# A change to a kernel

A Trainium2 kernel in Tile for eight cores. Each change is traced through the code before it is run; then its result is given, and at the end why.

## The inputs

From the reference program:

~~~python
D_MODEL = 1024
BATCH = 1
SEQ = 512
DEPTH = 1
ATT_HEADS = 8
ATT_HEAD_DIM = 128
KV_LATENT = 256
IDX_HEADS = 8
IDX_DIM = 64
TOPK_MAX = 256
Q_BLOCK = 128
ATT_SCALE = ATT_HEAD_DIM ** -0.5
INDEX_SCALE = (IDX_HEADS ** -0.5) * (IDX_DIM ** -0.5)
DN_HEADS = 8
DN_DK = 128
DN_DV = 128
CONV_WIDTH = 4
CHUNK = 64
N_GROUPS = 4
EXPERTS_PER_GROUP = 8
N_EXPERTS = N_GROUPS * EXPERTS_PER_GROUP
EXPERT_TOPK = 2
EXPERT_FF = 512
MOE_BLOCK = 128
LN_EPS = 1e-5
RMS_EPS = 1e-6
ATT_Q_COLS = ATT_HEADS * ATT_HEAD_DIM
IDX_Q_COLS = IDX_HEADS * IDX_DIM
DN_QK_COLS = DN_HEADS * DN_DK
DN_V_COLS = DN_HEADS * DN_DV
CONV_CH = 2 * DN_QK_COLS + DN_V_COLS
COL_SIZES = (ATT_Q_COLS, KV_LATENT, IDX_Q_COLS, IDX_DIM, IDX_HEADS,
             CONV_CH, DN_HEADS, DN_HEADS, DN_V_COLS, 2 * D_MODEL)
N_IN = sum(COL_SIZES)
SPLITS = tuple(int(v) for v in np.cumsum(COL_SIZES)[:-1])
kernel_name = 'hybrid_dsa_gated_deltanet_hier_moe'
_drawn_inputs = setup_float32
def setup_float32(seed: int = 0) -> dict:
    key = jax.random.key(0)
    ks = jax.random.split(key, 24)
    f32 = jnp.float32
    L, D = DEPTH, D_MODEL
    beta = (8.0 * DEPTH) ** -0.25
    def nrm(k, shape, scale):
        return jax.random.normal(k, shape, f32) * scale
    dt = jnp.exp(jax.random.uniform(ks[10], (L, DN_HEADS), f32, math.log(1e-3), math.log(1e-1)))
    return {
        'x': nrm(ks[0], (BATCH, SEQ, D), 1.0),
        'c': nrm(ks[1], (BATCH, D), 1.0),
        'w_ada': nrm(ks[2], (L, D, 6 * D), 0.1 * D ** -0.5),
        'b_ada': nrm(ks[3], (L, 6 * D), 0.01),
        'w_in': nrm(ks[4], (L, D, N_IN), D ** -0.5),
        'kv_norm_g': 1.0 + nrm(ks[5], (L, KV_LATENT), 0.02),
        'w_uk': nrm(ks[6], (L, ATT_HEADS, KV_LATENT, ATT_HEAD_DIM), KV_LATENT ** -0.5),
        'w_uv': nrm(ks[7], (L, ATT_HEADS, KV_LATENT, ATT_HEAD_DIM), KV_LATENT ** -0.5),
        'conv_w': nrm(ks[8], (L, CONV_WIDTH, CONV_CH), CONV_WIDTH ** -0.5),
        'a_log': jnp.log(jax.random.uniform(ks[9], (L, DN_HEADS), f32, 1.0, 16.0)),
        'dt_bias': dt + jnp.log(-jnp.expm1(-dt)),
        'dn_norm_g': 1.0 + nrm(ks[11], (L, DN_DV), 0.02),
        'w_br_att': nrm(ks[12], (L, ATT_Q_COLS, D), ATT_Q_COLS ** -0.5),
        'w_br_dn': nrm(ks[13], (L, DN_V_COLS, D), DN_V_COLS ** -0.5),
        'w_out': nrm(ks[14], (L, D, D), beta * D ** -0.5),
        'w_route_grp': nrm(ks[15], (L, D, N_GROUPS), D ** -0.5),
        'w_route_exp': nrm(ks[16], (L, D, N_EXPERTS), D ** -0.5),
        'w_gate': nrm(ks[17], (L, N_EXPERTS, D, EXPERT_FF), D ** -0.5),
        'w_up': nrm(ks[18], (L, N_EXPERTS, D, EXPERT_FF), D ** -0.5),
        'w_down': nrm(ks[19], (L, N_EXPERTS, EXPERT_FF, D), beta * EXPERT_FF ** -0.5),
        'ln_g': 1.0 + nrm(ks[20], (L, 2, D), 0.02),
        'ln_b': nrm(ks[21], (L, 2, D), 0.02),
    }
def setup_float32(seed=0):
    import zlib
    import numpy as np
    out = dict(_drawn_inputs(seed))
    spreads = {}
    factors = {'b_ada': 3.471, 'kv_norm_g': 8.0, 'dn_norm_g': 28.463}
    for name, (base, spread) in spreads.items():
        noise = np.random.default_rng([zlib.crc32(name.encode()), seed]).standard_normal(out[name].shape)
        drawn = base * np.exp(spread * noise) if base else spread * noise
        out[name] = jnp.asarray(drawn.astype(out[name].dtype))
    for name, factor in factors.items():
        out[name] = (out[name] * factor).astype(out[name].dtype)
    return out
def setup_inputs():
    return {k: jnp.asarray(v).astype(jnp.bfloat16) for k, v in setup_float32(0).items()}
~~~

## The kernel

This version passes the check below. Parts that the changes do not touch are left out, as marked.

~~~python
# ... lines 1 to 3 stand in the diff
f32 = mybir.dt.float32
bf16 = mybir.dt.bfloat16
f16 = mybir.dt.float16
i32 = mybir.dt.int32
A = mybir.ActivationFunctionType
O = mybir.AluOpType
G8 = [list(range(8))]
NEG = -1e30
ALPHA = 2.0 ** 0.25
LN_EPS = 1e-5
RMS_EPS = 1e-6
ATT_SCALE = 128.0 ** -0.5
IDX_SCALE = (8.0 ** -0.5) * (64.0 ** -0.5)
C_QA, C_KV, C_QI, C_KI, C_WI, C_Q, C_K, C_V, C_A, C_B, C_Z, C_G = (
    0, 1024, 1280, 1792, 1856, 1864, 2888, 3912, 4936, 4944, 4952, 5976)
CAP = 64
# ... lines 20 to 28 left out
def _consts():
# ... lines 30 to 33 left out
    pair = (p[:, None] % 64 == p[None, :] % 64).astype(np.float16)
# ... lines 35 to 40 left out
    iota = np.tile(np.arange(CAP, dtype=np.float16)[None], (128, 1))
# ... lines 42 to 47 left out
def kernel(tc, ins, outs):
    nc = tc.nc
    dbg = getattr(tc, "_dbg", None)
    pid = nc.partition_id()
    V, S, P, T = nc.vector, nc.scalar, nc.gpsimd, nc.tensor
    w_in = ins["w_in"][0]
    K = _consts()
    def kp(ap):
        return ap.rearrange("(k p) f -> p k f", p=128)
    with tc.sbuf_pool(name="sb", bufs=1) as cp, tc.psum_pool(name="ps", bufs=8) as pp:
        def PS(dt=f32):
            return pp.tile([128, 512] if dt == f32 else [128, 1024], dt, tag="ps", name="ps")
        def W(name):
            return cp.tile([128, 4096], bf16, name=name, tag="W", bufs=12)
        def F(name, shape=(128, 512)):
            return cp.tile(list(shape), f32, name=name, tag="F", bufs=7)
        def H(name, shape=(128, 512), dt=f16):
            return cp.tile(list(shape), dt, name=name, tag="H", bufs=18)
        def H2(name, shape, dt=f16):
            return cp.tile(list(shape), dt, name=name, tag="H2", bufs=6)
        def B8(name, shape, dt=f16):
            return cp.tile(list(shape), dt, name=name, tag="B8", bufs=2)
        def B4(name, shape, dt=f16):
            return cp.tile(list(shape), dt, name=name, tag="B4", bufs=3)
        def C(name, shape, dt=f32, **kw):
            return cp.tile(list(shape), dt, name=name, **kw)
        def act(out, in_, func, **kw):
            return S.activation(out, in_, func, **kw)
        def v4(ap):
            return ap.rearrange("p (a b) -> p a b", b=128)
# ... lines 78 to 80 left out
        def LD(out, in_):
            i = nc.sync.dma_start(out=out, in_=in_).ins
            if len(loads) >= 4:
                tc.add_manual_dep(i, loads[-4].name, DEP, reason="few loads in flight")
            loads.append(i)
        rowb = C("rowb", [64, 128], bf16)
        rows = C("rows", [64, 128], bf16)
        V.memset(rowb[:], 0.0)
        V.memset(rows[:], 0.0)
        ident = C("ident", [128, 128], f16)
        identb = C("identb", [128, 128], bf16)
        ccol = C("ccol", [128, 1], bf16)
        nc.scalar.dma_start(out=ident[:], in_=nc.inline_tensor(K["ident"], name="c_ident")[:, :])
# ... lines 94 to 104 left out
        for i in range(4):
            LD(out=x_sb[:, i], in_=x_src[:, i])
        rd = nc.gpsimd.dma_start
        rd(out=sm[:, 0:1], in_=ins["a_log"][0, bass.ds(pid, 1)].partition_broadcast(128))
        rd(out=sm[:, 1:2], in_=ins["dt_bias"][0, bass.ds(pid, 1)].partition_broadcast(128))
        for j in range(3):
            rd(out=rows[6 + 4 * j:10 + 4 * j, :], in_=ins["conv_w"][0][:, bass.ds(pid * 128 + 1024 * j, 128)])
        rd(out=rows[18:20, :], in_=ins["kv_norm_g"][0].rearrange("(k p) -> k p", p=128))
# ... lines 113 to 118 stand in the diff
            for j in range(2):
                k0 = 4 * i + 2 * j
                LD(out=t[:, 2 * j:2 * j + 2], in_=kp(w_in[:, C_QI:C_QI + 584])[:, k0:k0 + 2])
# ... lines 122 to 130 stand in the diff
        def ld_dn(j, c0):
            LD(out=wdn[:, :, 128 * j:128 * j + 128], in_=kp(w_in[:, bass.ds(pid * 128 + c0, 128)]))
        ld_dn(1, C_K)
        wkv = wt0[:, 2048:4096].rearrange("p (k f) -> p k f", k=8)
        LD(out=wkv, in_=kp(w_in[:, C_KV:C_KV + 256]))
        ld_dn(0, C_Q)
        wada2 = W("wada2")
# ... lines 138 to 141 left out
        dmask = C("dmask", [128, 128], bf16)
# ... lines 143 to 146 left out
        nc.gpsimd.dma_start(out=dmask[:], in_=nc.inline_tensor(K["dmask"], name="c_dmask")[:, :])
        wqa = []
# ... lines 149 to 153 left out
        wqa = [wqa[k // 4][:, k % 4] for k in range(8)]
# ... lines 155 to 172 left out
        LD(out=wrt[:, :, 0:4], in_=kp(ins["w_route_grp"][0]))
        LD(out=wrt[:, :, 4:36], in_=kp(ins["w_route_exp"][0]))
# ... lines 175 to 202 left out
        ones16 = C("ones16", [128, 128], f16)
# ... lines 204 to 211 left out
        V.scalar_tensor_tensor(out=tc1[:], in0=tch[:], scalar=1.0, in1=cf[:], op0=O.add, op1=O.mult)
        cond = C("cond", [128, 1], f16)
        V.tensor_scalar(out=cond[:], in0=tc1[:], scalar1=0.5, scalar2=None, op0=O.mult)
        def modpart(w, n, nm):
            mps = PS()
            for m in range(n):
                T.matmul(mps[:, m:m + 1], w[:, 128 * m:128 * m + 128], cond[:, 0:1], start=True, stop=True)
            modm = C("modm" + nm, [128, n])
            V.tensor_copy(modm[:], mps[:, 0:n])
            moda = C("moda" + nm, [128, 8, n])
            with tc.collective(replica_groups=G8, shared_outs=[moda[:]], sems=1, stream="mod" + nm) as cc:
                cc.remote_dma_broadcast_einops(moda[:], modm[:], remote_sem=cc.sems[0], repeat="R p f -> S p R f")
                cc.wait_inc(cc.sems[0], 16, acquire=[moda[:]])
            return moda
# ... lines 226 to 232 left out
        for t in range(4):
# ... lines 234 to 240 left out
            else:
                act(dst, src, A.Copy)
            if t == 1:
                bps = PS(bf16)
                T.transpose(bps[:, 0:64], rowb[:, :], identb[0:64, 0:64])
                bcol = C("bcol", [128, 48])
                V.tensor_copy(bcol[:], bps[:, 0:48])
                for o in (8, 32):
# ... lines 249 to 260 stand in the diff
        def bc(ap, n=64):
            return ap.unsqueeze(2).broadcast_to([128, 8, n])
        def bc4(ap, h, n=64):
            return ap[:, 4 * h:4 * h + 4].unsqueeze(2).broadcast_to([128, 4, n])
        wk32 = F("wk32", (128, 8, 64))
        wkhl = H2("wkhl", [128, 8, 2, 64])
        hof = F("hof", (128, 8, 64))
# ... lines 268 to 273 left out
        V.tensor_tensor(out=wab2[:], in0=wab[:], in1=bc(sc1, 2), op=O.mult)
        V.tensor_tensor(out=shl[:, :, 1], in0=sh1, in1=shl[:, :, 0], op=O.subtract)
# ... lines 276 to 293 left out
        with tc.issue_after(shi):
            smf = C("smf", [128, 2])
            V.tensor_copy(smf[:], sm[:])
            eal = C("eal", [128, 1])
            act(eal[:], smf[:, 0:1], A.Exp)
        av = C("av", [128, 4])
        V.tensor_scalar(out=av[:], in0=ab[:, 0:8:2], scalar1=smf[:, 1:2], scalar2=None, op0=O.add)
        ax = C("ax", [128, 4])
        V.tensor_scalar(out=ax[:], in0=av[:], scalar1=-1.0, scalar2=None, op0=O.mult)
        V.tensor_tensor(out=ax[:], in0=ax[:], in1=av[:], op=O.min)
        ex = C("ex", [128, 4])
# ... lines 305 to 308 left out
        V.tensor_scalar(out=beta[:], in0=tb[:], scalar1=1.0, scalar2=0.5, op0=O.add, op1=O.mult)
# ... lines 310 to 315 left out
        for h in range(2):
            hs = slice(4 * h, 4 * h + 4)
            V.tensor_tensor(out=wk32[:, hs], in0=wA2[h], in1=bc4(sc1, h), op=O.mult)
            act(wkhl[:, hs, 0], wk32[:, hs], A.Copy)
            V.tensor_tensor(out=hlo[:, hs], in0=hof[:, hs], in1=hhi[:, hs], op=O.subtract)
            V.tensor_tensor(out=wkhl[:, hs, 1], in0=wk32[:, hs], in1=wkhl[:, hs, 0], op=O.subtract)
        for k in (0, 2, 3, 4):
# ... lines 323 to 337 stand in the diff
            for hl in (hhi, hlo):
                for g_ in range(2):
                    sl = slice(64 * g_, 64 * g_ + 64)
                    fl = dict(start=k == 0 and hl is hhi, stop=k == 7 and hl is hlo, skip_group_check=True)
                    T.matmul(qtok[sl, 0:256], hl[:, k], wA[k][:, 256 * g_:256 * g_ + 256], **fl)
        kps = PS()
# ... lines 344 to 349 stand in the diff
        kb2 = C("kb2", [64, 2])
        V.tensor_copy(kb2[:], kbp[0:64, 0:2])
        V.tensor_tensor(out=kb[0:64, :], in0=kb2[:, 0:1], in1=kb2[:, 1:2], op=O.add)
        qh = cp.tile([128, 4, 64], f16, name="qh", tag="HH", bufs=16)
        ql_ = cp.tile([128, 4, 64], f16, name="ql_", tag="HH", bufs=16)
        act(qh[:].rearrange("p a b -> p (a b)"), qtok[:, 0:256], A.Copy)
        V.tensor_tensor(out=ql_[:].rearrange("p a b -> p (a b)"), in0=qtok[:, 0:256],
                        in1=qh[:].rearrange("p a b -> p (a b)"), op=O.subtract)
# ... lines 358 to 374 left out
        act(kh[:], kps[:], A.Identity, bias=kb[:, 0:1])
        V.scalar_tensor_tensor(out=kl[:], in0=kps[:], scalar=kb[:, 0:1], in1=kh[:], op0=O.add, op1=O.subtract)
        for g_ in range(2):
            sl = slice(64 * g_, 64 * g_ + 64)
            for k in range(8):
                for hl in (hhi, hlo):
                    T.matmul(wps[sl, 0:4], hl[:, k], wA[k][:, 576 + 4 * g_:580 + 4 * g_],
                             start=k == 0 and hl is hhi, stop=k == 7 and hl is hlo)
# ... lines 383 to 431 stand in the diff
        sq = H("sq")
        act(sq[:], kT[:], A.Square)
        wk_ = F("wk_", (128, 256))
        for g_ in range(2):
            sl = slice(64 * g_, 64 * g_ + 64)
            V.tensor_tensor(out=wk_[sl], in0=sps[sl, 256 * g_:256 * g_ + 256], in1=cb[sl, 256 * g_:256 * g_ + 256],
                            op=O.add)
# ... lines 439 to 455 stand in the diff
                T.matmul(gps[:, 128 * n:128 * n + 128], ghl[:, i, n:n + 1].broadcast_to([128, 128]), tri16,
                         start=i == 0, stop=i == 1)
# ... lines 458 to 481 stand in the diff
        V.reciprocal(bkk[:], rs8[:])
# ... lines 483 to 501 stand in the diff
        zg = H("zg", (128, 4, 128))
        def zmm(i):
            ps = PS()
            for n in (0, 1):
                for k in range(8):
                    T.matmul(ps[:, 128 * n:128 * n + 128], hT[:, k, 128 * (2 * i + n):128 * (2 * i + n) + 128],
                             wdn[:, k, 384:512], start=k == 0, stop=k == 7)
            tz = F("tz", (128, 256))
# ... lines 510 to 516 stand in the diff
            return cp.tile([128, 2, 128], f16, name=name, tag="HH", bufs=16)
        def f2(t):
            return t[:].rearrange("p a b -> p (a b)")
# ... lines 520 to 532 stand in the diff
                        T.transpose(xp[:, 128 * n:128 * n + 128], z[:, n], ident[:])
                    x_ = HH(f"X{hf}")
                    act(f2(x_), xp[:, 0:256], A.Copy)
                    Xc[hf] = x_
        csq = F("csq", (64, 256))
        css = C("css", [64, 1])
        act(csq[:], ckp[0:64, 0:256], A.Square, accum_out=css[:])
        cms = C("cms", [64, 1])
        V.tensor_scalar(out=cms[:], in0=css[:], scalar1=1.0 / 256, scalar2=RMS_EPS, op0=O.mult, op1=O.add)
        crs = C("crs", [64, 1])
# ... lines 543 to 548 stand in the diff
        with tc.collective(replica_groups=G8, shared_outs=[ck[:]], sems=1, stream="ckv") as cc:
            cc.remote_dma_broadcast_einops(ck[:], cko[:], remote_sem=cc.sems[0],
                                           repeat="R (a b) f -> S (R a) b f", sizes={"a": 16, "b": 4})
            cc.wait_inc(cc.sems[0], 16, acquire=[ck[:]])
        with tc.issue_after(lti):
            eGr = H("eGr")
            act(eGr[:], gps[:], A.Exp)
# ... lines 556 to 561 left out
            etl = C("etl", [128, 4])
            act(etl[:], tl[:], A.Exp)
            dgl = C("dgl", [128, 2, 128], f16)
            for n in range(1, 3):
                P.tensor_scalar(out=dgl[:, n - 1], in0=ident[:], scalar1=gl[:, n:n + 1], scalar2=0.0, op0=O.mult,
                                op1=O.add)
            rk = C("rk", [128, 4])
            P.tensor_tensor(out=rk[:], in0=rs8[:], in1=mhalf[:, 0:4], op=O.pow)
            bke = C("bke", [128, 4])
            V.tensor_tensor(out=bke[:], in0=bkk[:], in1=eG[:], op=O.mult)
# ... lines 572 to 587 stand in the diff
            for hh in range(4):
                for c in range(2):
                    o = (hh * 2 + c) * 128
                    T.transpose(ps[:, o:o + 128], wuk[:, 4 * h2 + hh, c], identb[:])
            act(wukT[:, 4 * h2:4 * h2 + 4], ps[:, :], A.Copy)
        gsc = C("gsc", [128, 2])
        V.tensor_scalar(out=gsc[:], in0=col[:, 18:20], scalar1=ATT_SCALE, scalar2=None, op0=O.mult)
        ckT = H2("ckT", [128, 2, 512])
        def mk_ckT():
            ctp = PS(f16)
            for c in range(2):
                for t in range(4):
                    T.transpose(ctp[:, 512 * c + 128 * t:512 * c + 128 * t + 128], ck[:, t, 128 * c:128 * c + 128],
                                ident[:])
            act(ckT[:].rearrange("p a b -> p (a b)"), ctp[:, :], A.Copy)
        def mk_ql(c):
            if c == 0:
                box["ql"] = H2("ql", [128, 2, 512])
            ps = PS()
            for h in range(8):
                T.matmul(ps[:, 64 * h:64 * h + 64], wukT[:, h, c], box["qa"][:, h], start=True, stop=True)
            act(box["ql"][:, c], ps[:], A.Copy, scale=gsc[:, c:c + 1])
        def gate(j, i):
            if j == 0 and i == 0:
                box["gts"] = H2("gts", [128, 8, 2, 64])
            ps = PS()
            for k in range(8):
                T.matmul(ps[:, 0:256], wgt[:, k, 128 * j:128 * j + 128], hT[:, k, 256 * i:256 * i + 256],
                         start=k == 0, stop=k == 7)
            tg = F("tg", (128, 256))
# ... lines 618 to 631 stand in the diff
            tb2 = C("tb2", [64, 128])
            V.tensor_copy(tb2[:], top[64:128, :])
            mn = C("mn", [64, 128])
            V.tensor_tensor(out=mn[:, 0:127], in0=top[0:64, 0:127], in1=tb2[:, 126::-1], op=O.min)
            V.tensor_tensor(out=mn[:, 127:128], in0=top[0:64, 127:128], in1=tb2[:, 127:128], op=O.max)
            thr = C("thr", [128, 1])
            V.reduce_max(thr[0:64, :], mn[:], axis=mybir.AxisListType.X)
            V.tensor_copy(thr[64:128, :], thr[0:64, :])
            def kperm(t):
                return t[:].rearrange("p (a b) -> p b a", b=4)
            bv = bia[:].rearrange("p (b a) -> p b a", b=4)
            V.tensor_scalar(out=bv, in0=kperm(isc), scalar1=thr[:, 0:1], scalar2=NEG, op0=O.is_lt, op1=O.mult)
            V.tensor_tensor(out=bv, in0=bv, in1=kperm(cb), op=O.add)
# ... lines 645 to 647 left out
        def att_s(j):
# ... lines 649 to 666 left out
        def att_p(j):
            pr, dg = at[j]["pr"], at[j]["dg"]
            ptp = PS()
            for b in range(4):
                T.matmul(ptp[:, 128 * b:128 * b + 128], pr[:, 128 * b:128 * b + 128], dg[:], start=True, stop=True)
            pT = H("pT")
            V.tensor_copy(pT[:], ptp[:])
            at[j]["pT"] = pT
        def att_o(j):
# ... lines 676 to 682 left out
            act(olT[:, 0, js], ol[:, 0:128], A.Copy, scale=col[:, 18:19])
            V.tensor_scalar(out=olT[:, 1, js], in0=ol[:, 128:256], scalar1=col[:, 19:20], scalar2=None, op0=O.mult)
        def att_y():
            yps = PS()
            for h in range(8):
                for c in range(2):
# ... lines 689 to 695 stand in the diff
                p1 = PS()
                for n in range(2):
                    T.matmul(p1[:, 128 * n:128 * n + 128], bl[hf][l][:, n], Xc[hf][:, n], start=True, stop=True)
# ... lines 699 to 716 stand in the diff
                    T.matmul(p2[:, 0:256], ident[:], f2(Xc[hf]), start=True, stop=False, skip_group_check=True)
                    for n in range(2):
                        T.matmul(p2[:, 128 * n:128 * n + 128], Zc[hf][:, n], Pm[hf][:, n], start=False,
                                 stop=True, skip_group_check=True)
                    xn = HH(f"X{hf}")
                    act(f2(xn), p2[:, 0:256], A.Copy)
                p3 = PS()
# ... lines 724 to 763 stand in the diff
        for hf in range(2):
            for n in range(2):
                m = 2 * hf + n
                ns = slice(128 * m, 128 * m + 128)
                T.matmul(ups[:, ns], Zc[hf][:, n], vti[:, m], start=m == 0, stop=m == 0, skip_group_check=True)
                if m > 0:
                    T.matmul(wtp[:, ns], kti[:, m], Zc[hf][:, n], start=True, stop=True)
# ... lines 771 to 776 left out
        def scan(n):
            ns = slice(128 * n, 128 * n + 128)
            y = cp.tile([128, 128], f16, name="yv", bufs=2)
            S16 = sc["S"]
            if n > 0:
                T.matmul(ups[:, ns], WT[:, n], S16[:], start=False, stop=True, skip_group_check=True)
            act(y[:], ups[:, ns], A.Copy)
            if n > 0:
                T.matmul(ops_[:, ns], qTe[:, ns], S16[:], start=True, stop=False, skip_group_check=True)
            if n < 3:
                sp2 = PS()
                if n > 0:
                    T.matmul(sp2[:, 0:128], dgl[:, n - 1], S16[:], start=True, stop=False)
                T.matmul(sp2[:, 0:128], ktl[:, n], y[:], start=n == 0, stop=True)
                Sn = cp.tile([128, 128], f16, name="S16", bufs=2)
                act(Sn[:], sp2[:, 0:128], A.Copy)
                sc["S"] = Sn
            T.matmul(ops_[:, ns], qkT[:, n], y[:], start=n == 0, stop=True, skip_group_check=True)
        oss = C("oss", [128, 4])
        orr = C("orr", [128, 4])
        on = H("on", (128, 4, 128))
# ... lines 798 to 805 stand in the diff
        att_p(0)
        scan(2)
        osq_(1)
        att_s(2)
        scan(3)
        osq_(2)
        osq_(3)
        V.scalar_tensor_tensor(out=oss[:], in0=oss[:], scalar=1.0 / 128, in1=qe[:], op0=O.mult, op1=O.add)
        P.tensor_tensor(out=orr[:], in0=oss[:], in1=mhalf[:, 0:4], op=O.pow)
        att_o(0)
        att_p(1)
        att_s(3)
        att_o(1)
        fil()
        otp = PS(f16)
        for n in range(4):
            V.scalar_tensor_tensor(out=on[:, n], in0=ops_[:, 128 * n:128 * n + 128], scalar=orr[:, n:n + 1],
                                   in1=zg[:, n], op0=O.mult, op1=O.mult)
            T.transpose(otp[:, 128 * n:128 * n + 128], on[:, n], ident[:])
        gh = C("gh", [128, 1])
        V.tensor_scalar(out=gh[:], in0=col[:, 20:21], scalar1=0.5, scalar2=None, op0=O.mult)
        ydn = H("ydn")
        act(ydn[:], otp[:, 0:512], A.Copy, scale=gh[:, 0:1])
        yda = H("yda", (128, 8, 64))
# ... lines 830 to 832 left out
            cc.wait_inc(cc.sems[0], 16, acquire=[yda[:]])
        att_p(2)
# ... lines 835 to 841 stand in the diff
            cc.remote_dma_broadcast_einops(gta[:].rearrange("p r j f -> p r (j f)"),
                                           box["gts"][:].rearrange("p s j f -> p s (j f)"),
# ... lines 844 to 847 left out
        V.tensor_tensor(out=G2[:], in0=col[:, 21:29], in1=s2p, op=O.mult)
        B2 = C("B2", [128, 8])
        V.tensor_tensor(out=B2[:], in0=col[:, 29:37], in1=s2p, op=O.mult)
        V.tensor_tensor(out=B2[:], in0=B2[:], in1=sh2, op=O.add)
        grow = []
        for i, gv in enumerate((gt1, gt2)):
            gp = C(f"gp{i}", [128, 8])
            V.tensor_scalar(out=gp[:], in0=gv, scalar1=1.0, scalar2=None, op0=O.add)
            dgv = H2(f"dgv{i}", [128, 8, 128])
            P.tensor_tensor(out=dgv[:], in0=ident[:].unsqueeze(1).broadcast_to([128, 8, 128]), in1=bc(gp[:], 128),
                            op=O.mult)
            ps = PS()
            for t in range(4):
                for h in range(2):
                    T.matmul(ps[64 * h:64 * h + 64, 128 * t:128 * t + 128], ones16[:, 0:64], dgv[:, 4 * h + t],
                             start=True, stop=True)
            gr = C(f"grow{i}", [128, 512], f32)
            act(gr[:], ps[:], A.Copy)
            grow.append(gr)
        xa = C("xa", [128, 512])
        P.tensor_scalar(out=xa[:], in0=xts[:], scalar1=ALPHA, scalar2=0.0, op0=O.mult, op1=O.add)
        wr2 = C("wr2", [128, 8, 36], f16)
        V.tensor_tensor(out=wr2[:], in0=wrt[:], in1=bc(G2[:], 36), op=O.mult)
        B2r = H("B2r", (128, 8, 64))
# ... lines 872 to 892 left out
        V.tensor_tensor(out=m2[:], in0=r3(brd), in1=gta[:, :, 1, :], op=O.mult)
        bra = proj64(wbr[1], yat)
        m1 = F("m1", (128, 8, 64))
        V.tensor_tensor(out=m1[:], in0=r3(bra), in1=gta[:, :, 0, :], op=O.mult)
        mg = H("mg", (128, 8, 64))
        V.tensor_tensor(out=mg[:], in0=m1[:], in1=m2[:], op=O.add)
# ... lines 899 to 923 left out
        V.tensor_tensor(out=yg[:], in0=yo[:], in1=grow[0][:], op=O.mult)
# ... lines 925 to 941 left out
        V.tensor_tensor(out=lgt[:], in0=rps[0:64, 0:36], in1=rbias[:], op=O.add)
# ... lines 943 to 945 left out
        V.tensor_scalar(out=goh[:], in0=lgt[:, 0:4], scalar1=gm[:, 0:1], scalar2=NEG, op0=O.is_lt, op1=O.mult)
        ngm = C("ngm", [64, 1])
        V.tensor_scalar(out=ngm[:], in0=gm[:], scalar1=-1.0, scalar2=None, op0=O.mult)
        lem = C("lem", [64, 4, 8])
        V.tensor_tensor(out=lem[:], in0=lgt[:, 4:36].rearrange("p (a b) -> p a b", a=4),
                        in1=goh[:].unsqueeze(2).broadcast_to([64, 4, 8]), op=O.add)
# ... lines 952 to 958 left out
        V.tensor_scalar(out=nt1[:], in0=t8[:, 0:1], scalar1=-1.0, scalar2=None, op0=O.mult)
# ... lines 960 to 964 left out
        V.scalar_tensor_tensor(out=dn2[:], in0=e2[:], scalar=1.0, in1=gsum[:], op0=O.add, op1=O.mult)
# ... lines 966 to 968 left out
        V.tensor_scalar(out=pe2[:], in0=pe[:], scalar1=rdn2[:, 0:1], scalar2=None, op0=O.mult)
        mgate = C("mgate", [64, 32], f16)
        V.scalar_tensor_tensor(out=mgate[:], in0=lef, scalar=t8[:, 1:2], in1=pe2[:], op0=O.is_ge, op1=O.mult)
        allg = C("allg", [128, 4, 32], f16)
        with tc.collective(replica_groups=G8, shared_outs=[allg[:]], sems=1, stream="gate") as cc:
# ... lines 974 to 980 left out
        P.tensor_tensor(out=x1a[:], in0=n16[:], in1=lnf[0][:], op=O.mult)
        P.tensor_tensor(out=x1a[:], in0=x1a[:], in1=lnf[1][:], op=O.add)
# ... lines 983 to 985 left out
        V.tensor_scalar(out=sel[:], in0=gat[:], scalar1=0.0, scalar2=None, op0=O.is_gt)
# ... lines 987 to 996 left out
        V.tensor_tensor(out=pos[:], in0=pps[:, 0:16], in1=self_, op=O.mult)
        pos16 = C("pos16", [128, 16], f16)
        V.tensor_scalar(out=pos16[:], in0=pos[:], scalar1=-1.0, scalar2=None, op0=O.add)
# ... lines 1000 to 1004 left out
        V.tensor_scalar(out=gf[:], in0=gat[:].rearrange("p a b -> p (a b)"), scalar1=0.5, scalar2=None, op0=O.mult)
# ... lines 1006 to 1085 left out
        V.tensor_tensor(out=yg2[:], in0=fps[:], in1=grow[1][:], op=O.mult)
        n2 = F("n2")
        layer_norm(yg2[:], x1a[:], n2[:], "2")
        V.tensor_tensor(out=n2[:], in0=n2[:], in1=lnr[:, 2], op=O.mult)
        x2 = H("x2", dt=bf16)
        V.tensor_tensor(out=x2[:], in0=n2[:], in1=lnr[:, 3], op=O.add)
# ... lines 1092 to 1101 left out
~~~

## The check

Each version is built for the chip and then run in the instruction-level simulator with its race detector on. The run must end, and the outputs must be finite and agree with the reference within bounds. A version can fail by a data race, a semaphore race, a deadlock, NaN or inf, wrong values, a read of memory that it has not written, or a refusal by the build. The simulator fills memory that was never written with NaN and refuses most reads of bytes that still belong to an earlier tile. Tile gives a tile its slot at its first write; tiles of one tag take their slots in the order in which the code first writes them, while other ready work may be reordered; a deadlock over slots is found when the kernel is built.

## Change 1, to the kernel above

~~~diff
--- before.py
+++ after.py
@@ -1,3 +1,4 @@
+from contextlib import nullcontext
 import numpy as np
 import concourse.bass as bass
 from concourse import mybir
@@ -113,6 +114,9 @@
         rd(out=rows[20:21, :], in_=ins["dn_norm_g"][0].rearrange("(k p) -> k p", p=128))
         rd(out=rows[21:29, :], in_=ins["ln_g"][0, 0].rearrange("(k p) -> k p", p=128))
         rd(out=rows[29:37, :], in_=ins["ln_b"][0, 0].rearrange("(k p) -> k p", p=128))
+        wab = C("wab", [128, 8, 2], bf16)
+        for j, c0 in enumerate((C_A, C_B)):
+            LD(out=wab[:, :, j:j + 1], in_=kp(w_in[:, bass.ds(pid + c0, 1)]))
         wA = []
         for i in range(2):
             t = W(f"wA{i}")[:, 0:2336].rearrange("p (k f) -> p k f", k=4)
@@ -122,9 +126,6 @@
             wA.append(t)
         wA2 = [t[:, :, 512:576] for t in wA]
         wA = [wA[k // 4][:, k % 4] for k in range(8)]
-        wab = C("wab", [128, 8, 2], bf16)
-        for j, c0 in enumerate((C_A, C_B)):
-            LD(out=wab[:, :, j:j + 1], in_=kp(w_in[:, bass.ds(pid + c0, 1)]))
         blob = C("blob", [128, 320 + 7 * 128], f16)
         LD(out=blob[:], in_=nc.inline_tensor(K["blob"], name="c_blob")[:, :])
         wdn = W("wdn")[:].rearrange("p (k f) -> p k f", k=8)
@@ -249,12 +250,8 @@
                     V.tensor_scalar(out=bcol[:, o:o + 8], in0=bcol[:, o:o + 8], scalar1=1.0, scalar2=None, op0=O.add)
         xo = H("xo", (128, 8, 64), bf16)
         V.tensor_copy(xo[:], xT[:, :, bass.ds(pid * 64, 64)])
-        cps2 = PS(bf16)
-        T.transpose(cps2[:, 0:64], rows[:, :], identb[0:64, 0:64])
-        col = C("col", [128, 64])
-        V.tensor_copy(col[:], cps2[:, 0:64])
         wrmp = PS()
-        for i in range(8):
+        for i in range(14):
             T.matmul(wrmp[:], ident[:], x_sb[:, i % 4, 0:512], start=True, stop=True)
         mod1 = modsum(moda1, 16, 0, "s1")
         sh1, sc1 = mod1[:, 0:8], mod1[:, 8:16]
@@ -323,15 +320,6 @@
             hTv(k)
         for k in (1, 5, 6):
             hTa(k)
-        cdg = B4("cdg", [128, 12, 128])
-        for i in (4, 5, 6, 7, 0, 1, 2, 3, 8, 9, 10, 11):
-            P.tensor_scalar(out=cdg[:, i], in0=ident[:], scalar1=col[:, 6 + i:7 + i], scalar2=0.0,
-                            op0=O.mult, op1=O.add)
-        tri16 = blob[:, 0:128]
-        pair = C("pair", [128, 128])
-        P.tensor_copy(pair[:], blob[:, 128:256])
-        iota = blob[:, 256:320]
-        lvl = blob[:, 320:1216].rearrange("p (a b) -> p a b", a=7)
         qtok = PS()
         wps = PS()
         for k in range(8):
@@ -344,6 +332,19 @@
         def kmm(a, b):
             for k in range(a, b):
                 T.matmul(kps[:], wkhl[:, k], xT[:, k], start=k == 0, stop=k == 7)
+        cps2 = PS(bf16)
+        T.transpose(cps2[:, 0:64], rows[:, :], identb[0:64, 0:64])
+        col = C("col", [128, 64])
+        V.tensor_copy(col[:], cps2[:, 0:64])
+        cdg = B4("cdg", [128, 12, 128])
+        for i in (4, 5, 6, 7, 0, 1, 2, 3, 8, 9, 10, 11):
+            P.tensor_scalar(out=cdg[:, i], in0=ident[:], scalar1=col[:, 6 + i:7 + i], scalar2=0.0,
+                            op0=O.mult, op1=O.add)
+        tri16 = blob[:, 0:128]
+        pair = C("pair", [128, 128])
+        P.tensor_copy(pair[:], blob[:, 128:256])
+        iota = blob[:, 256:320]
+        lvl = blob[:, 320:1216].rearrange("p (a b) -> p a b", a=7)
         kmm(0, 3)
         kb = C("kb", [128, 1])
         V.memset(kb[:], 0.0)
@@ -383,49 +384,59 @@
         wix = C("wix", [128, 4])
         V.tensor_scalar(out=wix[:], in0=wps[:, 0:4], scalar1=IDX_SCALE, scalar2=None, op0=O.mult)
         acc = F("acc")
+        box = {}
         def iscore(j):
             ips = PS()
             T.matmul(ips[:], qT2[0][:, j], kh[:], start=True, stop=False)
             T.matmul(ips[:], qT2[1][:, j], kh[:], start=False, stop=False)
             T.matmul(ips[:], qT2[0][:, j], kl[:], start=False, stop=True)
             rl = F("rl")
-            act(rl[:], ips[:], A.Relu)
+            box["rl"] = act(rl[:], ips[:], A.Relu).ins
             if j == 0:
                 V.tensor_scalar(out=acc[:], in0=rl[:], scalar1=wix[:, 0:1], scalar2=None, op0=O.mult)
             else:
                 V.scalar_tensor_tensor(out=acc[:], in0=rl[:], scalar=wix[:, j:j + 1], in1=acc[:],
                                        op0=O.mult, op1=O.add)
-        def dproj(j):
-            ps = PS()
-            for k in range(8):
+        def dproj(j, a=0, b=8):
+            if a == 0:
+                box["p"] = PS()
+            ps = box["p"]
+            for k in range(a, b):
                 T.matmul(ps[:], wdn[:, k, 128 * j:128 * j + 128], hT[:, k], start=k == 0, stop=k == 7)
+            if b < 8:
+                return None
             raw = H("raw", (128, 516))
             P.memset(raw[:, 0:3], 0.0)
             act(raw[:, 3:515], ps[:], A.Copy)
             return raw
-        def dconv(j, raw):
-            ps2 = PS()
-            for i in range(4):
+        def dconv(j, raw, a=0, b=4):
+            if a == 0:
+                box["c"] = PS()
+            ps2 = box["c"]
+            for i in range(a, b):
                 T.matmul(ps2[:], cdg[:, 4 * j + i], raw[:, i:i + 512], start=i == 0, stop=i == 3)
+            if b < 4:
+                return None
             th = F("th")
             act(th[:], ps2[:], A.Tanh, scale=0.5)
             s = H(f"s{j}")
-            V.scalar_tensor_tensor(out=s[:], in0=th[:], scalar=1.0, in1=ps2[:], op0=O.add, op1=O.mult)
+            box["s"] = V.scalar_tensor_tensor(out=s[:], in0=th[:], scalar=1.0, in1=ps2[:], op0=O.add, op1=O.mult).ins
             return s
         for j in range(4):
             iscore(j)
         rawk = dproj(1)
-        lnx = C("lnx", [128, 4])
-        act(lnx[:], ex[:], A.Ln, bias=1.0)
-        wrm = C("wrm", [128, 1])
-        act(wrm[:], ex[:, 0:1], A.Exp)
-        sp_ = C("sp_", [128, 4])
-        V.scalar_tensor_tensor(out=sp_[:], in0=av[:], scalar=0.0, in1=lnx[:], op0=O.max, op1=O.add)
-        g = C("g", [128, 4])
-        V.tensor_scalar(out=g[:], in0=sp_[:], scalar1=eal[:, 0:1], scalar2=-1.0, op0=O.mult, op1=O.mult)
-        ghl = C("ghl", [128, 2, 4], f16)
-        V.tensor_copy(ghl[:, 0], g[:])
-        V.tensor_tensor(out=ghl[:, 1], in0=g[:], in1=ghl[:, 0], op=O.subtract)
+        with tc.issue_after(box["rl"]):
+            lnx = C("lnx", [128, 4])
+            act(lnx[:], ex[:], A.Ln, bias=1.0)
+            wrm = C("wrm", [128, 1])
+            act(wrm[:], ex[:, 0:1], A.Exp)
+            sp_ = C("sp_", [128, 4])
+            V.scalar_tensor_tensor(out=sp_[:], in0=av[:], scalar=0.0, in1=lnx[:], op0=O.max, op1=O.add)
+            g = C("g", [128, 4])
+            V.tensor_scalar(out=g[:], in0=sp_[:], scalar1=eal[:, 0:1], scalar2=-1.0, op0=O.mult, op1=O.mult)
+            ghl = C("ghl", [128, 2, 4], f16)
+            V.tensor_copy(ghl[:, 0], g[:])
+            V.tensor_tensor(out=ghl[:, 1], in0=g[:], in1=ghl[:, 0], op=O.subtract)
         sps = PS()
         T.matmul(sps[:], pair[:], acc[:], start=True, stop=True)
         kT = dconv(1, rawk)
@@ -439,17 +450,21 @@
         isc = F("isc")
         act(isc[:], sps[:], A.Copy)
         top = C("top", [128, 128])
-        state = {"r": 0}
+        state = {"r": 0, "pin": None}
         def topk(n=1):
             for _ in range(n):
                 r = state["r"]
                 if r >= 16:
                     return
-                V.max(top[:, 8 * r:8 * r + 8], wk_[:])
-                if r < 15:
-                    V.match_replace(out=wk_[:], in_to_replace=top[:, 8 * r:8 * r + 8], in_values=wk_[:],
-                                    imm_value=-3e38)
+                with (tc.issue_after(state["pin"]) if state["pin"] is not None else nullcontext()):
+                    V.max(top[:, 8 * r:8 * r + 8], wk_[:])
+                    if r < 15:
+                        V.match_replace(out=wk_[:], in_to_replace=top[:, 8 * r:8 * r + 8], in_values=wk_[:],
+                                        imm_value=-3e38)
                 state["r"] += 1
+        topk(1)
+        state["pin"] = box["s"]
+        topk(1)
         gps = PS()
         for n in range(4):
             for i in range(2):
@@ -458,24 +473,13 @@
         gcp = PS()
         for i in range(2):
             T.matmul(gcp[:, 0:4], tri16, ghl[:, i], start=i == 0, stop=i == 1)
-        rawq = dproj(0)
         ckp = PS()
         for k in range(8):
             T.matmul(ckp[0:64, 0:256], hhi[:, k], wkv[:, k], start=k == 0, stop=k == 7)
-        Gc = C("Gc", [128, 4])
-        V.tensor_copy(Gc[:], gcp[:, 0:4])
-        Gl = C("Gl", [128, 4])
-        V.tensor_copy(Gl[:], gps[:, 127:512:128])
-        dT = F("dT", (128, 4, 128))
-        for n in range(4):
-            V.scalar_tensor_tensor(out=dT[:, n], in0=gps[:, 128 * n:128 * n + 128], scalar=Gc[:, n:n + 1],
-                                   in1=dmask[:], op0=O.subtract, op1=O.add)
-        dT16 = H("dT16", (128, 4, 128))
-        act(dT16[:], dT[:], A.Exp)
         ssq_ps = PS()
         for n in range(4):
             T.matmul(ssq_ps[:, n:n + 1], sq[:, 128 * n:128 * n + 128], ones16[:, 0:1], start=True, stop=True)
-        rawv = dproj(2)
+        rawq = dproj(0, 0, 3)
         rs8 = C("rs8", [128, 4])
         V.tensor_scalar(out=rs8[:], in0=ssq_ps[:, 0:4], scalar1=4 * RMS_EPS, scalar2=None, op0=O.add)
         bkk = C("bkk", [128, 4])
@@ -483,19 +487,34 @@
         V.tensor_tensor(out=bkk[:], in0=bkk[:], in1=beta[:], op=O.mult)
         bkl = C("bkl", [128, 2, 4], bf16)
         V.tensor_copy(bkl[:, 0], bkk[:])
-        V.tensor_tensor(out=bkl[:, 1], in0=bkk[:], in1=bkl[:, 0], op=O.subtract)
+        state["pin"] = V.tensor_tensor(out=bkl[:, 1], in0=bkk[:], in1=bkl[:, 0], op=O.subtract).ins
         brow = PS()
         for n in range(4):
             for i in range(2):
                 T.matmul(brow[:, 128 * n:128 * n + 128], bkl[:, i, n:n + 1].broadcast_to([128, 128]), identb[:],
                          start=i == 0, stop=i == 1)
-        moda2 = modpart(wada2, 32, "2")
+        rawq = dproj(0, 3, 8)
+        topk(1)
+        Gc = C("Gc", [128, 4])
+        V.tensor_copy(Gc[:], gcp[:, 0:4])
+        nGc = C("nGc", [128, 4])
+        V.tensor_scalar(out=nGc[:], in0=Gc[:], scalar1=-1.0, scalar2=None, op0=O.mult)
+        Gl = C("Gl", [128, 4])
+        V.tensor_copy(Gl[:], gps[:, 127:512:128])
+        dT = F("dT", (128, 4, 128))
+        for n in range(4):
+            act(dT[:, n], gps[:, 128 * n:128 * n + 128], A.Identity, bias=nGc[:, n:n + 1])
+        P.tensor_tensor(out=dT[:], in0=dT[:], in1=dmask[:].unsqueeze(1).broadcast_to([128, 4, 128]), op=O.add)
+        dT16 = H("dT16", (128, 4, 128))
+        act(dT16[:], dT[:], A.Exp)
         kTs = H("kTs")
-        V.tensor_tensor(out=kTs[:], in0=kT[:], in1=brow[:], op=O.mult)
+        state["pin"] = V.tensor_tensor(out=kTs[:], in0=kT[:], in1=brow[:], op=O.mult).ins
         kkp = PS()
         for n in range(4):
             ns = slice(128 * n, 128 * n + 128)
             T.matmul(kkp[:, ns], kT[:, ns], kTs[:, ns], start=True, stop=True)
+        topk(1)
+        qT = dconv(0, rawq)
         LT = H("LT", (128, 4, 128))
         lti = V.tensor_tensor(out=LT[:].rearrange("p a b -> p (a b)"), in0=kkp[:],
                               in1=dT16[:].rearrange("p a b -> p (a b)"), op=O.mult).ins
@@ -510,7 +529,6 @@
             act(tz[:], ps[:, 0:256], A.Tanh, scale=0.5)
             V.scalar_tensor_tensor(out=zg[:, 2 * i:2 * i + 2].rearrange("p a b -> p (a b)"), in0=tz[:], scalar=1.0,
                                    in1=ps[:, 0:256], op0=O.add, op1=O.mult)
-        zmm(0)
         Zc, Xc, bl = [None] * 2, [None] * 2, [[None] * 7 for _ in range(2)]
         idb = ident[:].unsqueeze(1).broadcast_to([128, 2, 128])
         def HH(name):
@@ -520,13 +538,13 @@
         for l in range(7):
             for hf in range(2):
                 t = HH(f"bl{l}{hf}")
-                eng = V if l < 2 else P
+                eng = V if l < 1 else P
                 eng.tensor_tensor(out=t[:], in0=LT[:, 2 * hf:2 * hf + 2],
                                   in1=lvl[:, l].unsqueeze(1).broadcast_to([128, 2, 128]), op=O.mult)
                 bl[hf][l] = t
                 if l == 0:
                     z = HH(f"Z{hf}")
-                    V.tensor_tensor(out=z[:], in0=idb, in1=t[:], op=O.subtract)
+                    state["pin"] = V.tensor_tensor(out=z[:], in0=idb, in1=t[:], op=O.subtract).ins
                     Zc[hf] = z
                     xp = PS(f16)
                     for n in range(2):
@@ -543,6 +561,7 @@
         P.tensor_tensor(out=crs[:], in0=cms[:], in1=mhalf[0:64, 0:1], op=O.pow)
         cko = C("cko", [64, 256], f16)
         act(cko[:], ckp[0:64, 0:256], A.Copy, scale=crs[:, 0:1])
+        moda2 = modpart(wada2, 32, "2")
         mod2 = modsum(moda2, 32, 16, "s2")
         gt1, sh2, sc2, gt2 = (mod2[:, 8 * i:8 * i + 8] for i in range(4))
         ck = H2("ck", [128, 4, 256])
@@ -572,16 +591,15 @@
             bkh = C("bkh", [128, 4])
             V.tensor_tensor(out=bkh[:], in0=beta[:], in1=rk[:], op=O.mult)
             V.tensor_scalar(out=bkh[:], in0=bkh[:], scalar1=0.5, scalar2=None, op0=O.mult)
-        box = {}
-        def qa_half(i):
+        def qa_part(i):
             if i == 0:
                 box["qa"] = H("qa", (128, 8, 64))
             qap = PS()
-            for h in range(4):
+            for h in range(2):
                 for k in range(8):
-                    T.matmul(qap[:, 64 * h:64 * h + 64], wqa[k][:, 128 * (4 * i + h):128 * (4 * i + h) + 128],
+                    T.matmul(qap[:, 64 * h:64 * h + 64], wqa[k][:, 128 * (2 * i + h):128 * (2 * i + h) + 128],
                              hhi[:, k], start=k == 0, stop=k == 7)
-            act(box["qa"][:, 4 * i:4 * i + 4].rearrange("p a b -> p (a b)"), qap[:, 0:256], A.Copy)
+            act(box["qa"][:, 2 * i:2 * i + 2].rearrange("p a b -> p (a b)"), qap[:, 0:128], A.Copy)
         wukT = B4("wukT", [128, 8, 2, 128], bf16)
         def uk(h2):
             ps = PS(bf16)
@@ -618,14 +636,6 @@
             act(tg[:], ps[:, 0:256], A.Tanh, scale=0.5)
             P.tensor_scalar(out=box["gts"][:, 4 * i:4 * i + 4, j, :], in0=tg[:].rearrange("p (s f) -> p s f", s=4),
                             scalar1=1.0, scalar2=0.5, op0=O.add, op1=O.mult)
-        fill = [lambda: zmm(1), lambda: qa_half(0), lambda: qa_half(1), lambda: uk(0), lambda: uk(1),
-                lambda: mk_ckT(), lambda: (mk_ql(0), mk_ql(1)),
-                lambda: gate(0, 0), lambda: gate(0, 1), lambda: gate(1, 0), lambda: gate(1, 1)]
-        fill.reverse()
-        def fil(n=1):
-            for _ in range(n):
-                if fill:
-                    fill.pop()()
         bia = F("bia")
         def threshold():
             topk(16)
@@ -689,7 +699,68 @@
                     T.matmul(yps[:, 64 * h:64 * h + 64], wuv[:, h, c], olT[:, c, 64 * h:64 * h + 64], start=c == 0,
                              stop=c == 1)
             return yps
-        FILLS = {1: 0, 2: 0, 3: 1, 4: 2, 5: 3, 6: 1}
+        fine = []
+        def piece(f):
+            fine.append(f)
+        for a in (0, 2, 4, 6):
+            piece(lambda a=a: box.__setitem__("rawv", dproj(2, a, a + 2)))
+        for a in (0, 2):
+            piece(lambda a=a: box.__setitem__("vT", dconv(2, box["rawv"], a, a + 2)))
+        piece(lambda: qk())
+        for a in range(4):
+            piece(lambda a=a: qa_part(a))
+        piece(lambda: kv_t())
+        piece(lambda: uk(0))
+        piece(lambda: uk(1))
+        piece(lambda: mk_ckT())
+        piece(lambda: (mk_ql(0), mk_ql(1)))
+        for i in range(2):
+            piece(lambda i=i: zmm(i))
+        for j in range(2):
+            for i in range(2):
+                piece(lambda j=j, i=i: gate(j, i))
+        fine.reverse()
+        def fil(n=1):
+            for _ in range(n):
+                if fine:
+                    fine.pop()()
+        def qk():
+            sqq = H("sq")
+            act(sqq[:], qT[:], A.Square)
+            qkp = PS()
+            for n in range(4):
+                ns = slice(128 * n, 128 * n + 128)
+                T.matmul(qkp[:, ns], kT[:, ns], qT[:, ns], start=True, stop=True)
+            sq2 = PS()
+            for n in range(4):
+                T.matmul(sq2[:, n:n + 1], sqq[:, 128 * n:128 * n + 128], ones16[:, 0:1], start=True, stop=True)
+            qe = C("qe", [128, 4])
+            V.tensor_scalar(out=qe[:], in0=sq2[:, 0:4], scalar1=4 * RMS_EPS, scalar2=128.0 * RMS_EPS, op0=O.add,
+                            op1=O.mult)
+            qTe = H("qTe")
+            P.tensor_tensor(out=qTe[:], in0=qT[:], in1=eGr[:], op=O.mult)
+            qkT = H("qkT", (128, 4, 128))
+            V.tensor_tensor(out=qkT[:].rearrange("p a b -> p (a b)"), in0=qkp[:],
+                            in1=dT16[:].rearrange("p a b -> p (a b)"), op=O.mult)
+            box.update(qe=qe, qTe=qTe, qkT=qkT)
+        def kv_t():
+            vT = box["vT"]
+            ktp = PS(f16)
+            for n in range(4):
+                T.transpose(ktp[:, 128 * n:128 * n + 128], kT[:, 128 * n:128 * n + 128], ident[:])
+            vtp = PS(f16)
+            for n in range(4):
+                T.transpose(vtp[:, 128 * n:128 * n + 128], vT[:, 128 * n:128 * n + 128], ident[:])
+            ktl, kti, vti = H("ktl", (128, 4, 128)), H("kti", (128, 4, 128)), H("vti", (128, 4, 128))
+            def sc4(v):
+                return v[:].unsqueeze(2).broadcast_to([128, 4, 128])
+            V.tensor_tensor(out=kti[:], in0=v4(ktp[:, 0:512]), in1=sc4(bke), op=O.mult)
+            V.tensor_tensor(out=vti[:], in0=v4(vtp[:, 0:512]), in1=sc4(bkh), op=O.mult)
+            V.tensor_tensor(out=ktl[:, 0:3], in0=v4(ktp[:, 0:384]),
+                            in1=etl[:, 0:3].unsqueeze(2).broadcast_to([128, 3, 128]), op=O.mult)
+            box.update(ktl=ktl, kti=kti, vti=vti)
+        FA = {1: 1, 2: 1, 3: 1, 4: 1, 5: 1, 6: 1}
+        FB = {1: 1, 2: 1, 3: 1, 4: 1, 5: 1, 6: 3}
         for l in range(1, 7):
             Pm = [None] * 2
             for hf in range(2):
@@ -699,18 +770,7 @@
                 pm = HH(f"Pm{hf}")
                 act(f2(pm), p1[:, 0:256], A.Copy, scale=-1.0)
                 Pm[hf] = pm
-            if l == 1:
-                qT = dconv(0, rawq)
-            elif l == 2:
-                vT = dconv(2, rawv)
-            elif l == 3:
-                sqq = H("sq")
-                act(sqq[:], qT[:], A.Square)
-                qkp = PS()
-                for n in range(4):
-                    ns = slice(128 * n, 128 * n + 128)
-                    T.matmul(qkp[:, ns], kT[:, ns], qT[:, ns], start=True, stop=True)
-            fil(FILLS[l])
+            fil(FA[l])
             for hf in range(2):
                 if l < 6:
                     p2 = PS()
@@ -724,40 +784,14 @@
                 for n in range(2):
                     T.matmul(p3[:, 128 * n:128 * n + 128], Pm[hf][:, n], Zc[hf][:, n], start=True, stop=True)
                 zn = HH(f"Z{hf}")
-                V.tensor_tensor(out=f2(zn), in0=p3[:, 0:256], in1=f2(Zc[hf]), op=O.add)
+                state["pin"] = V.tensor_tensor(out=f2(zn), in0=p3[:, 0:256], in1=f2(Zc[hf]), op=O.add).ins
                 Zc[hf] = zn
                 if l < 6:
                     Xc[hf] = xn
-            topk(1)
-            if l == 3:
-                sq2 = PS()
-                for n in range(4):
-                    T.matmul(sq2[:, n:n + 1], sqq[:, 128 * n:128 * n + 128], ones16[:, 0:1], start=True, stop=True)
-                qe = C("qe", [128, 4])
-                V.tensor_scalar(out=qe[:], in0=sq2[:, 0:4], scalar1=4 * RMS_EPS, scalar2=128.0 * RMS_EPS, op0=O.add,
-                                op1=O.mult)
-                qTe = H("qTe")
-                P.tensor_tensor(out=qTe[:], in0=qT[:], in1=eGr[:], op=O.mult)
-                qkT = H("qkT", (128, 4, 128))
-                V.tensor_tensor(out=qkT[:].rearrange("p a b -> p (a b)"), in0=qkp[:],
-                                in1=dT16[:].rearrange("p a b -> p (a b)"), op=O.mult)
-            elif l == 4:
-                ktp = PS(f16)
-                for n in range(4):
-                    T.transpose(ktp[:, 128 * n:128 * n + 128], kT[:, 128 * n:128 * n + 128], ident[:])
-                vtp = PS(f16)
-                for n in range(4):
-                    T.transpose(vtp[:, 128 * n:128 * n + 128], vT[:, 128 * n:128 * n + 128], ident[:])
-                ktl, kti, vti = H("ktl", (128, 4, 128)), H("kti", (128, 4, 128)), H("vti", (128, 4, 128))
-                def sc4(v):
-                    return v[:].unsqueeze(2).broadcast_to([128, 4, 128])
-                V.tensor_tensor(out=kti[:], in0=v4(ktp[:, 0:512]), in1=sc4(bke), op=O.mult)
-                V.tensor_tensor(out=vti[:], in0=v4(vtp[:, 0:512]), in1=sc4(bkh), op=O.mult)
-                V.tensor_tensor(out=ktl[:, 0:3], in0=v4(ktp[:, 0:384]),
-                                in1=etl[:, 0:3].unsqueeze(2).broadcast_to([128, 3, 128]), op=O.mult)
-                topk(16)
-            elif l == 5:
-                threshold()
+            fil(FB[l])
+            topk(2)
+        qe, qTe, qkT, ktl, kti, vti = (box[n] for n in ("qe", "qTe", "qkT", "ktl", "kti", "vti"))
+        threshold()
         wtp = PS()
         ups = PS()
         WT = H("WT", (128, 4, 128))
@@ -798,8 +832,10 @@
         def osq_(n):
             osq = F("osq", (128, 128))
             act(osq[:], ops_[:, 128 * n:128 * n + 128], A.Square, accum_out=oss[:, n:n + 1])
+        fil(1)
+        scan(0)
+        fil(1)
         att_s(0)
-        scan(0)
         att_s(1)
         scan(1)
         osq_(0)
@@ -835,7 +871,7 @@
         fil()
         att_o(2)
         att_p(3)
-        while fill:
+        while fine:
             fil()
         gta = H2("gta", [128, 8, 2, 64])
         with tc.collective(replica_groups=G8, shared_outs=[gta[:]], sems=1, stream="gts") as cc:
~~~

### Trace

1. Hunks, in the diff's order.
   - Import: adds `nullcontext`.
   - `wab`: its tile and two `LD` calls move ahead of `wA`.
   - `col`: `cps2` (tag ps) and `col` move later, and the `wrmp` loop goes from 8 to 14 trips.
   - `cdg`, `pair`, `tri16`, `iota`, `lvl`: all move behind `def kmm`.
   - `box`, `dproj`, `dconv`: can now be split, keeping a PSUM tile in `box["p"]` and `box["c"]`. The `lnx` to `ghl` block goes under `issue_after(box["rl"])`.
   - `topk`: pinned behind `state["pin"]`, with two early calls.
   - `dT` chain: built by ScalarE with bias `nGc`, then GpSimd adds `dmask`. `rawv` leaves this place, and `rawq` is split 3 + 5.
   - `qT`: comes before `LT`. `zmm(0)` is removed before `Zc`. `bl` at level 1 goes to GpSimd.
   - `moda2`: moves behind `cko`.
   - `qa_half` (2 calls) becomes `qa_part` (4 calls).
   - `fill` becomes `fine`, with 20 pieces; `FILLS` becomes `FA` and `FB`.
   - `qk` and `kv_t` become functions that return through `box`.
   - Two `fil(1)` calls go around `scan(0)`. The last loop is now `while fine`.

2. `wrmp`: is an index out of range for i = 13? `x_sb[:, i % 4, 0:512]` gives 13 % 4 = 1, and the output stays one bank of 512 fp32. Closed by that line.

3. `col` and the `blob` views: is anything read before it exists? The printed readers are `cdg`, `pair`, `gps` (`tri16`), `gsc` and `lvl` in the `bl` loop, and all come after the new place. Lines 268 to 315 are partly left out, so nothing can be said of them. `rows` is loaded long before `T.transpose(cps2[:, 0:64], rows[:, :], ...)`.

4. `dT`: same value, legal operands? Before it was gps − Gc + dmask. Now `act(dT[:, n], gps..., A.Identity, bias=nGc[:, n:n + 1])` gives gps + (−Gc), and `P.tensor_tensor` adds `dmask` in SBUF. GpSimd reads only `dT` and `dmask`; the Trainium skill says it cannot touch PSUM, and here it does not. `nGc` is written by VectorE from `Gc` just above.

5. Split accumulation: can another tile replace `box["p"]` between parts? `rawq = dproj(0, 0, 3)` returns None, then `dproj(0, 3, 8)` takes the same `box["p"]`; between them only `brow` is written, in its own bank. The start flag is at k = 0 and stop at k = 7, once each. The four `dproj(2, a, a + 2)` pieces run k = 0..1, 2..3, 4..5, 6..7, and only the last one writes `raw`. No other `dproj` call comes between.

6. `topk` count: four early calls of one round, then six of `topk(2)`, makes 4 + 12 = 16. `threshold()` calls `topk(16)` and returns at once with r = 16. Each pin is an earlier VectorE instruction, so no edge points forward.

7. Slots: may a tag run short? `rawv` and `zg` are first written later than before, which shortens their lives. The HH order is the old one: 12 remaining `bl` tiles plus two Z and two X make 16, and each `Pm` follows the last read of its `bl`. PSUM near `brow` holds gps, gcp, ckp, `box["p"]` and brow, five of 8, once `sps` has been read into `isc` and `wk_`. In the loop the held tile adds one to p1, p2 and p3. No cycle is seen in the printed lines.

8. The `fine` queue, run by hand. Its order after `reverse` and `pop` is: 1–4 `dproj(2)`, 5–6 `dconv(2)`, 7 `qk`, 8–11 `qa_part`, 12 `kv_t`, 13–14 `uk`, 15 `mk_ckT`, 16 `mk_ql`, 17 `zmm(0)`, 18 `zmm(1)`, 19–22 gates. That is 22 pieces, so the 20 in step 1 is corrected.
   - l = 1: pieces 1 and 2.
   - l = 3: pieces 5 and 6. `vT` is set at 6, and `rawv` has been set at 4.
   - l = 6: `FA` gives piece 11, `FB` = 3 gives 12, 13 and 14.
   
   So `qe, qTe, qkT, ktl, kti, vti = (box[n] ...)` finds all six keys. `qa` is complete at piece 11, and `wukT` at 14.

9. Behind the loop. The first `fil(1)` runs 15 (`mk_ckT`), then `scan(0)`; the second `fil(1)` runs 16 (`mk_ql`), then `att_s(0)`. The printed lines from `att_s(0)` to `att_o(1)` contain no other `fil`. The single `fil()` behind `att_o(1)` therefore runs piece 17, `zmm(0)`.

10. Is `zg` whole when it is read? `zmm(i)` writes `zg[:, 2 * i:2 * i + 2]`, so i = 0 fills blocks 0 and 1 only. Directly after that `fil()` stands `for n in range(4):` with `V.scalar_tensor_tensor(out=on[:, n], ..., in1=zg[:, n], ...)`.
    - n = 0 and n = 1: written by `zmm(0)`.
    - n = 2: reads `zg[:, 2]`, which only `zmm(1)` writes.
    - n = 3: the same.
    
    `zmm(1)` is piece 18, and the next printed `fil()` comes behind `att_p(2)`, after `on`, `otp` and `ydn`. In the old code `zmm(0)` ran before `Zc` and `zmm(1)` was the first entry of `fill`, popped at l = 3, so both were earlier. The change put both behind `mk_ql`, and only one pop lies between there and the read.

11. Could reordering rescue it? The read comes first in the code, so Tile records `zmm(1)` as a write after that read and keeps it behind. No schedule gives blocks 2 and 3 their values in time. The bodies of `att_s` and `att_o` and lines 771 to 776 are partly left out; a `fil` inside them is not shown, and the verdict rests on the printed calls.

12. What do the bytes hold? `zg` is `H("zg", (128, 4, 128))`, tag H with 18 slots, and far more than 18 H tiles have been written by then (`sq`, `raw`, `s1`, `dT16`, `LT`, `eGr`, `qa`, `qTe`, `pT` and others). The slot that `zg` takes at `zmm(0)` was therefore most likely used by an earlier tile, and the second half of it still carries that tile's bytes. Were it fresh, the bytes would be unwritten NaN; either way the read itself is of data never written under `zg`.

13. Rest of the diff, briefly: the trailing `while fine` finishes the four gates before `gts` is broadcast, and `bke`, `bkh`, `etl` and `eGr` exist before `kv_t` and `qk` run.

14. Weighing: the read of `zg[:, 2]` and `zg[:, 3]` ahead of `zmm(1)` occurs on every schedule. No race or slot cycle was found ahead of it. The forecast is a refused read of bytes that `zg` never wrote, at the `on` loop with n = 2; NaN is the weaker alternative should the simulator let the read through.

Verdict before the run: it reads memory that it has not written, or goes out of bounds (chance of passing: 5 in 100).

### Result

The version read memory that it had not written, or went out of bounds.

~~~text
concourse.bass_interp.WorkerFailure: Worker process crashed during simulation: 1 (exit code 1), 2 (exit code 1), 3 (exit code 1), 4 (exit code 1), 5 (exit code 1), 6 (exit code 1), 8 (exit code 1)
Worker 1 raised RuntimeError: Attempt to read data for sbuf tensor zg_786 (id: 116) accessed memory that's potentially conflicting with
- s0_782 (line 66, id: 114)
(The other workers' errors are in this exception's `raised`, and on stderr.)
~~~

## Trying a fix

Step 10 found it: the refused tensor `zg_786` still holds bytes of `s0_782`, the tile of `qT`, where the `on` loop reads blocks 2 and 3. A repair must pop `zmm(1)` before that loop; a second pop behind `att_o(1)` keeps the new queue order.

~~~diff
--- before.py
+++ after.py
@@ -853,5 +853,5 @@
         att_s(3)
         att_o(1)
-        fil()
+        fil(2)
         otp = PS(f16)
         for n in range(4):
~~~

By the printed pops, 16 pieces are gone before this call, so `fil(2)` runs pieces 17 and 18 and all four blocks of `zg` are written before the loop. The first gate moves one pop earlier, to the `fil()` behind `att_p(2)`, so `gts` takes its H2 slot sooner; the old order took it sooner still. One more short-lived PSUM tile and `tz` stand there. A later fault hidden by the crash is the main risk, and a moderate one. Chance of passing: 85 in 100.

The patched version passed the check.

The run confirms the cause and the count of 16 earlier pops. The patch cures the fault: the second pop writes blocks 2 and 3 before the `on` loop, though the patched version was not run on a chip. It keeps the whole change and gives up the later place of `zmm(1)`, whose matmuls now stand ahead of `on`. The feared hidden fault did not show.

## Why change 1 failed

The check refuses most reads of bytes that still belong to an earlier tile, and a tile takes its whole slot at its first write, whichever part that write covers. So `zmm(0)` alone gave `zg` its slot while half of it stayed unwritten.

The earlier passing kernel ran `zmm(0)` before `Zc`, and `zmm(1)` was the first piece popped, at l = 3.

By the code a chip would be harmed too: stale convolution values would multiply into `on` and go into `ydn` (not run).

The trace in hindsight. The forecast was right, and steps 8 to 10 decided it. Step 1's "20 pieces" is false (22) and step 8 corrects it. Step 5's "between them only `brow` is written" is false: `rs8`, `bkk` and `bkl` are written there as well, though `brow` is the only PSUM tile. Step 12 named no old owner and said only that an earlier tile had "most likely" used the slot; the result confirms this. The NaN alternative of step 14 did not occur. Step 3's list of printed readers is incomplete: `gcp` also reads `tri16`, and `att_o`, `gh`, `G2` and `B2` read `col`; all come after the new place, so its conclusion stands. Steps 3 and 11 left the lines that are not printed open; the result fits step 11's reading that no hidden `fil` supplied the piece, and the patched version, with one more pop at the printed place, passed.

To carry over. When writers of parts of one tile are moved into a queue of deferred pieces, number the pieces and count the pops before the first read of each part, since one pop too few can leave that part holding an earlier tile's bytes.
